# A change to a kernel

A Trainium2 kernel in raw Bass. Each change is traced through the code before it is run; then its result is given, and at the end why.

## The inputs

From the reference program:

~~~python
D_MODEL = 1024
BATCH = 1
SEQ = 256
DEPTH = 1
GRID_W = 64
CTX_LEN = 256
MLA_HEADS = 8
MLA_Q_RANK = 256
MLA_KV_RANK = 256
MLA_NOPE = 64
MLA_ROPE = 32
MLA_V = 64
MLA_SCALE = (MLA_NOPE + MLA_ROPE) ** -0.5
Q_BLOCK = 128
RET_HEADS = 4
RET_DK = 128
RET_DV = 128
RET_CHUNK = 128
D_FF = 2816
CONV_WIDTH = 3
ROPE_BASE = 10000.0
EPS = 1e-6
MLA_WIDTH = MLA_HEADS * MLA_V
RET_WIDTH = RET_HEADS * RET_DV
MIX_WIDTH = MLA_WIDTH + RET_WIDTH
IN_SIZES = (MLA_Q_RANK, MLA_KV_RANK, MLA_ROPE, RET_HEADS * RET_DK, RET_HEADS * RET_DK, RET_WIDTH, RET_WIDTH)
IN_SPLITS = tuple(int(v) for v in np.cumsum(IN_SIZES)[:-1])
IN_COLS = int(sum(IN_SIZES))
DEPTH_2 = 2
N_A_LAYERS = DEPTH_2 // 2
N_B_LAYERS = DEPTH_2 - N_A_LAYERS
CHUNK = 128
GMLP_WIDTH = 2 * D_MODEL
GMLP_GROUPS = 16
GMLP_GROUP_DIM = GMLP_WIDTH // GMLP_GROUPS
N_HEADS = 16
HEAD_DIM = D_MODEL // N_HEADS
FFN_HIDDEN = -(-8 * D_MODEL // (3 * 256)) * 256
_drawn_inputs = setup_inputs
def setup_inputs(seed=0):
    out = dict(first_inputs(seed))
    for name, value in second_inputs(seed + 1).items():
        if name != "x":
            out[name + "_2"] = value
    return out
def setup_inputs(seed=0):
    import zlib
    import numpy as np
    out = dict(_drawn_inputs(seed))
    spreads = {}
    factors = {'g_norm1': 8.0,
     'g_q': 8.0,
     'w_uq': 2.672,
     'g_kv': 8.0,
     'g_ret': 8.0,
     'g_norm2': 8.0,
     'conv_b': 8.0,
     'g_final': 2.728,
     'ada_b_2': 2.688,
     'pre_mix_g_2': 3.007,
     'post_ffn_g_2': 2.966,
     'a_b_in_2': 64.0,
     'a_ln_g_2': 56.347,
     'a_ln_b_2': 64.0,
     'kv_ada_b_2': 8.0,
     'kv_norm_g_2': 4.241,
     'k_norm_g_2': 8.0,
     'b_q_norm_g_2': 7.738,
     'post_mix_g_2': 5.688,
     'a_b_s_2': 7.993}
    for name, (base, spread) in spreads.items():
        noise = np.random.default_rng([zlib.crc32(name.encode()), seed]).standard_normal(out[name].shape)
        drawn = base * np.exp(spread * noise) if base else spread * noise
        out[name] = __import__('jax').numpy.asarray(drawn.astype(out[name].dtype))
    for name, factor in factors.items():
        out[name] = (out[name] * factor).astype(out[name].dtype)
    return out
~~~

## The kernel

This version passes the check below. Parts that the changes do not touch are left out, as marked.

~~~python
from contextlib import ExitStack
import numpy as np
import concourse.bass as bass
from concourse import mybir
ALU = mybir.AluOpType
ACT = mybir.ActivationFunctionType
AX = mybir.AxisListType
F32 = mybir.dt.float32
F32R = mybir.dt.float32r
P = 128
TOK = 256
NT = TOK // P
D = 1024
KD = D // P
EPS = 1e-6
# ... lines 16 to 21 left out
NFF = FF // P
# ... lines 23 to 28 left out
UNIT = 2048
RAW = 4
HALF = 512
CONST_PARTS = [("ident", 128), ("ones", 128), ("tri", 128), ("neg", 128), ("cos_r", 128),
               ("sin_r", 128), ("cos_m", 32), ("sin_m", 32), ("diff", 512)]
CONST_AT = {}
# ... lines 35 to 52 left out
    half = ROPE // 2
# ... lines 54 to 67 left out
COL = {}
# ... lines 69 to 75 left out
CKV = 544
# ... lines 77 to 87 left out
W_HOME = 2
def split_no(u):
    return u if u < W_HOME else u - 1 if u < W_UQ else u - 1 - len(DIRECT)
N_X, N_CTX, N_RET, N_FF0, N_MIX1, N_FF1, N_KV, N_MIX2, N_FOX, N_FF2 = range(10)
GROUPS = [
# ... lines 93 to 114 left out
EX_COLS = {"shift_scale": (0, 16), "gate_shift": (8, 16), "scale_gate": (0, 8)}
# ... lines 116 to 122 left out
R_X, R_CTX, R_C, R_RET, R_FF0, R_FIN, R_MIX1, R_LN, R_PM1, R_FF1, R_PF1, R_KV, R_KH, R_QH, R_PM2, R_FF2, R_PF2 = range(17)
R_W = [2, 2, 6, 8, 4, 4, 4, 2, 4, 4, 4, 4, 32, 32, 4, 4, 4]
R_AT = [sum(R_W[:r]) for r in range(len(R_W) + 1)]
SQ_N = [2, 2, 6, 0, 3, 3, 3, 0, 3, 3, 3, 3, 0, 0, 3, 3, 3]
SQ_BASE = [sum(SQ_N[:r]) for r in range(len(SQ_N) + 1)]
WHOLE = (R_C, R_RET, R_LN, R_KH, R_QH)
RT_N = [1 if r in WHOLE and r != R_RET else 2 for r in range(17)]
MS_STEP = {R_C: 1, R_RET: 2, R_LN: 4, R_KH: 5, R_QH: 6}
RT_BASE = [sum(RT_N[:r]) for r in range(len(RT_N) + 1)]
XN_N = [2, 0, 2, 3, 3, 3, 3, 0, 2, 3]
# ... lines 133 to 140 stand in the diff
        def sb(name, shape, dt=F32):
            return ctx.enter_context(nc.sbuf_tensor(name, shape, dt))
        def sem(name):
            return ctx.enter_context(nc.semaphore(name))
        con = sb("con", [P, CONST_W])
        col = sb("col", [P, 3 * P])
        raw = sb("raw", [P, RAW, UNIT])
        wh_at = nc.sbuf_base + (-nc.sbuf_base) % 32
        wh = sb("wh", [P, 2, UNIT], F32R)
        wl_at = nc.sbuf_base + (-nc.sbuf_base) % 32
        wl = sb("wl", [P, 2, UNIT], F32R)
        au = sb("au", [P, 2, UNIT])
        acc = sb("acc", [P, UNIT])
        x = sb("x", [P, NT, D])
        gate = sb("gate", [P, 2, D])
        postg = sb("postg", [P, D])
        hraw = sb("hraw", [P, 2, HALF])
# ... lines 158 to 165 stand in the diff
        ms = sb("ms", [P, 128])
        rt = sb("rt", [P, 128])
        rs = sb("rs", [P, 128])
        lg = sb("lg", [P, 4, 8])
        bns = sb("bns", [P, 8, 6])
        bna = sb("bna", [P, 8, 2])
        nmax = sb("nmax", [P, 32])
        psumr = sb("psumr", [P, 32])
        prec = sb("prec", [P, 32])
        credit = sb("credit", [P, 16])
        f_rows = sb("f_rows", [FH, TOK])
        bf = sb("bf", [P, FH])
# ... lines 178 to 181 left out
        ident_r = sb("ident_r", [P, P], F32R)
        neg_r = sb("neg_r", [P, P], F32R)
        KB = 1024
        sb("gap", [P, (864 - nc.sbuf_base) % KB // 4])
        h_at = nc.sbuf_base + (-nc.sbuf_base) % 32
        h_area = sb("h_area", [P, 16 * KB // 4])
        r_at = nc.sbuf_base + (-nc.sbuf_base) % 32
        r_area = sb("r_area", [P, 64 * KB // 4])
        def in_h(name, kb, shape, dt=F32):
            return nc.alloc_sbuf_tensor_at(name, shape, dt, offset=h_at + int(kb * KB))
        def in_r(name, kb, shape, dt=F32):
            return nc.alloc_sbuf_tensor_at(name, shape, dt, offset=r_at + int(kb * KB))
# ... lines 194 to 200 stand in the diff
                  + [in_r(f"mod1_b{k}", 32 + 4 * k, [P, 2 * HALF])[:, :] for k in range(4)]]
        w2_hi = in_r("w2_hi", 32, [P, 2 * CKV], F32R)
        w2_lo = in_r("w2_lo", 36.25, [P, 2 * CKV], F32R)
        ch = in_r("ch", 0, [P, KD, TOK], F32R)
        cl = in_r("cl", 8, [P, KD, TOK], F32R)
        cx = in_r("cx", 16, [P, NT, D])
        xn_c = in_r("xn_c", 24, [P, NT, D])
# ... lines 208 to 257 left out
        ps = ctx.enter_context(nc.psum_tensor("ps", [P, 8, HALF], F32))
        def const(name):
            at = CONST_AT[name]
            return con[:, at:at + dict(CONST_PARTS)[name]]
        ident, ones = const("ident"), const("ones")
# ... lines 263 to 268 left out
        def column(name, first=0, k=0):
            at = COL[(name, first)] + k
            return col[:, at:at + 1]
        def columns(name, k, n, first=0):
            at = COL[(name, first)] + k
            return col[:, at:at + n]
# ... lines 275 to 278 left out
        def bcast(ap, at, n):
            ap = ap.unsqueeze(at)
            shape = list(ap.shape)
            shape[at] = n
            return ap.broadcast_to(tuple(shape))
        in_c = sem("in_c")
# ... lines 285 to 294 stand in the diff
        in_x = sem("in_x")
        in_ctx = sem("in_ctx")
        in_small = sem("in_small")
        raw_loaded = [sem(f"raw_loaded{i}") for i in range(RAW)]
        au_loaded = [sem(f"au_loaded{i}") for i in range(2)]
        acc_zeroed = sem("acc_zeroed")
        acc_biased = sem("acc_biased")
        mod1_loaded = [[sem(f"mod1_loaded_{h}{k}") for k in range(KD)] for h in "ab"]
# ... lines 303 to 309 left out
        ex_done = sem("ex_done")
        ex_taken = sem("ex_taken")
        cols_turned = sem("cols_turned")
        cols_ready = sem("cols_ready")
# ... lines 314 to 326 stand in the diff
        ms_ready = sem("ms_ready")
        rt_ready = sem("rt_ready")
        xn_ready = sem("xn_ready")
        x_ready = sem("x_ready")
# ... lines 331 to 338 left out
        dve_step = sem("dve_step")
# ... lines 340 to 422 left out
        for c0 in (CKV + 512, CKV + 1024, CKV, CKV + 1536):
# ... lines 424 to 455 left out
        for g in range(10):
            if g < 3:
                w, bias, c0 = a["w_ada"][0], a["b_ada"][0], g * 2048
            elif g < 6:
                w, bias, c0 = a["ada_w_2"][0], a["ada_b_2"][0], (g - 3) * 2048
            elif g == 6:
                w, bias, c0 = a["kv_ada_w_2"], a["kv_ada_b_2"], 0
            else:
                w, bias, c0 = a["ada_w_2"][1], a["ada_b_2"][1], (g - 7) * 2048
            ada.append((w[:, c0:c0 + 2048], bias[c0:c0 + 2048].rearrange("(r c) -> r c", r=1)))
        taken = []
        block = ctx.enter_context(nc.Block())
        @block.vector
        def _(dve):
            steps = [0]
            def link(ins):
                steps[0] += 1
                ins.then_inc(dve_step, 1)
                dve.wait_ge(dve_step, steps[0])
            def lo_part(u, s, i=None):
# ... lines 476 to 478 left out
                nc.vector.tensor_tensor(wl[:, s % 2, 0:n], raw[:, u % RAW, 0:n], wh[:, s % 2, 0:n].bitcast(F32),
                                        ALU.subtract).then_inc(lo_done, 1)
            def ada_part(v):
                g, k = v // 8, v % 8
                dve.wait_ge(au_loaded[v % 2], 16 * (v // 2 - 3))
                at = (16 if g > 2 else 0) + k
# ... lines 485 to 488 left out
                nc.vector.scalar_tensor_tensor(acc[:, :], au[:, v % 2, :], cs[:, at:at + 1], acc[:, :],
                                               ALU.mult, ALU.add).then_inc(acc_step, 1)
# ... lines 491 to 494 left out
            def extract_columns(g):
# ... lines 496 to 506 left out
                elif kind == "gate_shift":
                    nc.vector.tensor_copy(mod[:, n, 1, :], ps[:, ba, 0:8]).then_inc(ex_taken, 1)
# ... lines 509 to 528 left out
            def front_low(u):
# ... lines 530 to 535 left out
                nc.vector.tensor_tensor(wl[:, s % 2, D:], raw[:, u % RAW, D:], wh[:, s % 2, D:].bitcast(F32),
                                        ALU.subtract).then_inc(lo_done, 1)
# ... lines 538 to 543 left out
            def front_second(u):
                s = split_no(u)
                dve.wait_ge(hi_done, s + 1)
                nc.vector.tensor_tensor(wl[:, s % 2, D:], raw[:, u % RAW, D:], wh[:, s % 2, D:].bitcast(F32),
                                        ALU.subtract).then_inc(lo_done, 1)
                taken.append(("w", u))
            def take(u, front=False):
                if u >= N_UNITS:
                    return
                if front:
                    front_low(u)
                elif u not in DIRECT:
                    lo_part(u, split_no(u))
                taken.append(("w", u))
                if u in EXTRACT_AFTER:
                    extract(EXTRACT_AFTER[u])
                for v in ADA_AFTER.get(u, ()):
                    ada_part(v)
            def loop_ada_part(g, j, i):
# ... lines 563 to 565 left out
                nc.vector.scalar_tensor_tensor(acc[:, :], au[:, j, :], cs[:, bass.ds(16 + j + 2 * i, 1)], acc[:, :],
                                               ALU.mult, ALU.add).then_inc(acc_step, 1)
            def rstd(r, scale, src=None):
                c0, c1 = R_AT[r], R_AT[r + 1]
                nc.vector.tensor_scalar(ms[:, c0:c1], ss[:, c0:c1] if src is None else src, scale, EPS, ALU.mult,
                                        ALU.add).then_inc(ms_ready, 1)
# ... lines 572 to 585 left out
            def evac_low(n, lo, hi, pairs):
                for j in pairs:
                    k = 2 * j + 1
                    dve.wait_ge(turned, 4 * TURN_NO[n] + 2 * (j // 2) + 2)
                    dve.wait_ge(t_lo, 8 * n + max(k - 3, 0))
                    at = (j % 2) * TOK
                    nc.vector.tensor_scalar(hraw[:, 1, at:at + TOK], ps[:, TURN_BANKS[n][2 * (j // 2) + 1], at:at + TOK],
                                            mod[:, n, 0, k:k + 1], mod[:, n, 1, k:k + 1], ALU.mult, ALU.add)\
                        .then_inc(d_raw, 1)
                    for side in range(2):
                        kk = 2 * j + side
                        dve.wait_ge(t_hi, 8 * n + kk + 1)
                        nc.vector.tensor_tensor(lo[:, kk, :], hraw[:, side, at:at + TOK], hi[:, kk, :].bitcast(F32),
                                                ALU.subtract).then_inc(t_lo, 1)
# ... lines 600 to 602 left out
            def residual(t, parts, slot, ready, bank):
                for i, cc in enumerate(parts):
                    dve.wait_ge(*ready[i])
                    link(nc.vector.tensor_tensor(xn[:, t, cc], acc_part(t, cc, bank), gate[:, slot, cc], ALU.mult))
                    nc.vector.tensor_tensor(x[:, t, cc], x[:, t, cc], xn[:, t, cc], ALU.add).then_inc(x_ready, 1)
            def normed_residual(t, parts, slot, r, bank):
                for i, cc in enumerate(parts):
                    dve.wait_ge(sq_done, SQ_BASE[r] + 1 + t + i)
                    ins = nc.vector.tensor_tensor(xn[:, t, cc], acc_part(t, cc, bank), gate[:, slot, cc], ALU.mult)
                link(ins)
                row_rstd(r, t)
                for cc in parts:
                    nc.vector.scalar_tensor_tensor(x[:, t, cc], xn[:, t, cc], rs_of(r, t), x[:, t, cc], ALU.mult,
                                                   ALU.add).then_inc(x_ready, 1)
            def both_rows(place, last_unit, slot, r, x_base, bank=0):
                if r is None:
                    residual(0, whole, slot, ((acc_done, 2 * place + 1),), bank)
                    residual(1, halves, slot, ((acc_done, 2 * place + 2), (w_used, split_no(last_unit) + 1)), bank)
                else:
                    normed_residual(0, whole, slot, r, bank)
# ... lines 623 to 697 stand in the diff
            nc.vector.tensor_scalar(lg[:, 0, :], lg[:, 1, :], -1.0, None, ALU.mult)
            link(nc.vector.tensor_scalar(lg[:, 2, :], lg[:, 1, :], -float(TOK), None, ALU.mult))
            for h in range(RH):
                link(nc.vector.tensor_scalar(mask[:, h, 0:2, :], diff, lg[:, 1, 4 + h:5 + h], None, ALU.mult))
                nc.vector.scalar_tensor_tensor(mask[:, h, 0:2, :], diff, lg[:, 0, h:h + 1], mask[:, h, 0:2, :],
                                               ALU.mult, ALU.min).then_inc(arg_ready, 1)
            take(4)
# ... lines 705 to 739 left out
            for t in range(4):
# ... lines 741 to 745 left out
                nc.vector.tensor_copy(qk_st[:, t % 2, :, NOPE:QK], bcast(kpe[:, t, :], 1, MLA_H)).then_inc(k_full, 1)
# ... lines 747 to 766 left out
            for t in range(NT):
                nc.vector.tensor_tensor(o[:, t, 0:HALF].rearrange("p (h c) -> p h c", h=MLA_H),
                                        ps[:, t, :].rearrange("p (h c) -> p h c", h=MLA_H),
                                        bcast(prec[:, t:16:2], 2, MLA_V), ALU.mult).then_inc(o_ready, 1)
# ... lines 771 to 937 left out
            for b, (before, after) in enumerate((((62, 63), ()), ((64, 65), (66, 67)), ((68, 69), (70, 71)),
# ... lines 939 to 946 left out
                for q in range(2):
                    bias = bcast(bc[:, nb % 4, :].rearrange("p (g t) -> p g t", g=4)[:, 2 * q:2 * q + 2, :], 2, NT)
# ... lines 949 to 970 left out
            def head_sums(sq, r, done):
# ... lines 972 to 975 left out
                c0, c1 = R_AT[r], R_AT[r + 1]
                nc.vector.tensor_scalar(ms[:, c0:c1], ss[:, c0:c1], 1.0 / FD, EPS, ALU.mult,
                                        ALU.add).then_inc(ms_ready, 1)
# ... lines 979 to 986 left out
            for t in range(NT):
                c = R_AT[R_KH] + t * FH
                nc.vector.tensor_tensor(ka[:, t, :, 0:FD], k_st[:, t, :].rearrange("p (h c) -> p h c", h=FH),
                                        bcast(rs[:, c:c + FH], 2, FD), ALU.mult).then_inc(k_scaled, 1)
# ... lines 991 to 1002 left out
            nc.vector.tensor_scalar(e1, e1, 1.0, None, ALU.add).then_inc(f_pre, 1)
# ... lines 1004 to 1006 left out
            nc.vector.tensor_tensor(ls, mn, ln, ALU.subtract).then_inc(ls_ready, 1)
# ... lines 1008 to 1040 left out
            def fox_half(half):
# ... lines 1042 to 1044 left out
                for t in range(NT):
                    sums = prec[:, 16 * half + t:16 * half + 16:2]
# ... lines 1047 to 1086 left out
        def _(act):
            def hi_part(u, i=None):
                if u >= N_UNITS or u in DIRECT:
                    return
                s, n = split_no(u), width(u)
                more = 0 if i is None else 4 * i
                act.wait_ge(raw_loaded[u % RAW], 32 * (u // RAW + 1) + 8 * more)
                if s >= 2:
                    act.wait_ge(w_used, s - 1 + more)
                nc.scalar.activation(wh[:, s % 2, 0:n], raw[:, u % RAW, 0:n], ACT.Copy).then_inc(hi_done, 1)
            def front_high(u):
# ... lines 1098 to 1102 left out
                nc.scalar.activation(wh[:, s % 2, 0:D], raw[:, u % RAW, 0:D], ACT.Copy).then_inc(hi_first, 1)
                nc.scalar.activation(wh[:, s % 2, D:], raw[:, u % RAW, D:], ACT.Copy).then_inc(hi_done, 1)
            def squares(r, pieces, sqj=junk, first=0):
                for j, src in enumerate(pieces, first):
                    c = R_AT[r] + j
                    if SQ_BASE[r] + j >= 1:
                        act.wait_ge(sq_done, SQ_BASE[r] + j)
                    n = src.shape[1]
                    nc.scalar.activation(sqj[:, 0:n], src, ACT.Square, accum_out=ss[:, c:c + 1]).then_inc(sq_done, 1)
            def root(r, c0=None, c1=None, step=0):
                if c0 is None:
                    c0, c1 = R_AT[r], R_AT[r + 1]
                act.wait_ge(ms_ready, MS_STEP[r] + step)
                nc.scalar.activation(rt[:, c0:c1], ms[:, c0:c1], ACT.Sqrt).then_inc(rt_ready, 1)
            def row_root(r, t, split=False):
                c = R_AT[r]
                if not split:
                    act.wait_ge(sq_done, SQ_BASE[r] + t + 1)
                    nc.scalar.activation(rt[:, c + t:c + t + 1], ss[:, c + t:c + t + 1], ACT.Sqrt, scale=1.0 / D,
                                         bias=eps[:, :]).then_inc(rt_ready, 1)
                else:
                    act.wait_ge(sq_done, SQ_BASE[r] + 3)
                    act.wait_ge(beta_ready, links[0])
                    nc.scalar.activation(rt[:, c + 1:c + 2], ss[:, c + 2:c + 3], ACT.Sqrt, scale=1.0 / D,
                                         bias=rt[:, c + 2:c + 3]).then_inc(rt_ready, 1)
            def row_squares(r, t, src, ready):
                parts = (slice(0, D),) if t == 0 else (slice(0, HALF), slice(HALF, D))
                for i, cc in enumerate(parts):
                    act.wait_ge(*ready[i])
                    squares(r, [src(t, cc)], junk, t + i)
                    if t == 1 and i == 0:
                        c = R_AT[r]
                        act.wait_ge(sq_done, SQ_BASE[r] + 2)
                        nc.scalar.activation(rt[:, c + 2:c + 3], ss[:, c + 1:c + 2], ACT.Identity, scale=1.0 / D,
                                             bias=eps[:, :]).then_inc(beta_ready, 1)
# ... lines 1138 to 1154 left out
            def root_table():
                nc.scalar.activation(credit[:, used[0]:used[0] + 1], ident[:, 0:1], ACT.Sqrt)
                used[0] += 1
            def evac_high(n, hi, pairs):
                for j in pairs:
                    k = 2 * j
                    act.wait_ge(turned, 4 * TURN_NO[n] + 2 * (j // 2) + 1)
                    act.wait_ge(t_lo, 8 * n + max(k - 3, 0))
                    at = (j % 2) * TOK
                    nc.scalar.activation(hraw[:, 0, at:at + TOK], ps[:, TURN_BANKS[n][2 * (j // 2)], at:at + TOK],
                                         ACT.Identity, scale=mod[:, n, 0, k:k + 1], bias=mod[:, n, 1, k:k + 1])\
                        .then_inc(t_raw, 1)
                    act.wait_ge(t_raw, 4 * n + j + 1)
# ... lines 1168 to 1225 stand in the diff
            act.wait_ge(in_small, 16 * 4)
            nc.scalar.activation(lg[:, 1, :], lg[:, 3, :], ACT.Exp).then_inc(lg_exp, 1)
            hi_part(3)
            act.wait_ge(latents, 1)
            for t in range(4):
# ... lines 1231 to 1235 left out
            hi_part(4)
            def masks(h):
# ... lines 1238 to 1241 left out
                nc.scalar.activation(mask[:, h, 2:4, :], diff, ACT.Exp, scale=lg[:, 0, h:h + 1],
                                     bias=lg[:, 2, h:h + 1])
                nc.scalar.activation(mt[:, h % 2], diff, ACT.Exp, scale=lg[:, 1, 4 + h:5 + h],
                                     bias=lg[:, 2, 4 + h:5 + h]).then_inc(mask_exp, 1)
# ... lines 1246 to 1279 left out
            for t in range(NT):
                for part, (h0, h1) in enumerate(((0, 5), (5, 8))):
                    act.wait_ge(q_proj, 2 * t + part + 1)
                    nc.scalar.activation(qk_st[:, t, h0:h1, :],
                                         ps[:, 4 + 2 * t + part, 0:(h1 - h0) * QK].rearrange("p (h c) -> p h c",
                                                                                              h=h1 - h0),
                                         ACT.Copy).then_inc(q_evac, 1)
# ... lines 1287 to 1291 left out
            def turn_keys(t):
                for half in range(2):
                    act.wait_ge(k_turned, 2 * t + half + 1)
                    nc.scalar.activation(kt_m[:, 4 * half:4 * half + 4, t * P:(t + 1) * P],
                                         ps[0:QK, 2 * (t % 2) + half, :].rearrange("p (h c) -> p h c", h=4),
                                         ACT.Copy).then_inc(kt_ready, 1)
            for t in range(4):
                for half in range(2):
# ... lines 1300 to 1305 left out
                    nc.scalar.activation(qk_st[:, t % 2, 4 * half:4 * half + 4, 0:NOPE], src[:, :, 0:NOPE],
                                         ACT.Copy).then_inc(k_evac, 1)
# ... lines 1308 to 1310 left out
            def copy_probs(it):
# ... lines 1312 to 1314 left out
                nc.scalar.activation(prob_t[:, 1, :], ps[:, 7, :], ACT.Copy).then_inc(pt_act, 1)
            for it in range(2 * MLA_H):
# ... lines 1317 to 1319 left out
                nc.scalar.activation(prob[:, it % 2, :], ps[:, SCORE_BANKS[it % 4], :], ACT.Exp,
                                     bias=nmax[:, it:it + 1], accum_out=psumr[:, it:it + 1]).then_inc(p_ready, 1)
# ... lines 1322 to 1324 left out
            for q in range(6):
                act.wait_ge(r_turned, q + 1)
                if q < 2:
                    dst = rqt[:, 2 * q:2 * q + 2, :]
                    src = ps[:, 4 + q, :].rearrange("p (h t) -> p h t", h=2)
                    nc.scalar.activation(dst, src, ACT.Copy).then_inc(rt_evac, 1)
# ... lines 1331 to 1349 left out
            def ffn(f):
# ... lines 1351 to 1359 left out
                def first_step(pp, i=None):
                    more = 0 if i is None else 4 * i
                    c, bank = pp % 2, 4 + pp % 4
                    if f == 0:
                        up_wait(pp, i)
                        act.wait_ge(hid_pool, pp - 1 + CREDIT + more)
                        for half in range(2):
                            nc.scalar.activation(hu[:, c, half, :], ps[:, bank, half * TOK:(half + 1) * TOK],
                                                 ACT.Identity, scale=at_("conv_w", 0, 44 + half * NFF + pp, i),
                                                 bias=at_("conv_b", 0, half * NFF + pp, i)).then_inc(conv_base, 1)
# ... lines 1370 to 1378 left out
                def high_step(pp, i=None):
# ... lines 1380 to 1385 left out
                    nc.scalar.activation(dst, hid[:, pp % 2:pp % 2 + 1, :], ACT.Copy).then_inc(gh_done, 1)
# ... lines 1387 to 1428 left out
            for b, (before, after) in enumerate((((62, 63), ()), ((64, 65), (66, 67)), ((68, 69), (70, 71)),
# ... lines 1430 to 1437 left out
                nc.scalar.activation(yh[:, b % 2], yr[:, :, :], ACT.Copy).then_inc(yh_ready, 1)
# ... lines 1439 to 1463 left out
            nc.scalar.activation(f_rows[:, :], ps[0:FH, 4, 0:TOK], ACT.Copy).then_inc(f_copied, 1)
# ... lines 1465 to 1493 left out
            def fox_copy(h):
# ... lines 1495 to 1497 left out
                nc.scalar.activation(prob_ft[:, 1, :], ps[:, 7, 0:384], ACT.Copy).then_inc(fpt_act, 1)
            for h in range(FH):
# ... lines 1500 to 1502 left out
                for t in range(NT):
                    lo_, hi_ = (0, P) if t == 0 else (P, 3 * P)
                    nc.scalar.activation(prob_f[:, h % 2, lo_:hi_], ps[:, fox_bank(h), lo_:hi_], ACT.Exp,
                                         bias=nmax[:, 2 * h + t:2 * h + t + 1],
# ... lines 1507 to 1523 left out
        def _(pe):
# ... lines 1525 to 1534 left out
            def turn(n, src):
                for t in range(NT):
                    for b in range(4):
                        pe.wait_ge(xn_ready, XN_BASE[n] + 1 + (t if XN_N[n] == 2 or b < 2 else 2 * t))
                        for q in range(2):
                            k = 4 * (b // 2) + b % 2 + 2 * q
                            at = q * TOK + t * P
# ... lines 1542 to 1545 left out
            def column_products(g, j0, j1):
                c0, c1 = EX_COLS[GROUPS[g][0]]
# ... lines 1548 to 1553 left out
            def turn_heads_half(n, src, half):
                if half == 1:
                    pe.wait_ge(t_raw, 4 * n + 2)
                    pe.wait_ge(d_raw, 4 * n + 2)
                for t in range(NT):
                    if n == N_CTX:
                        pe.wait_ge(xnc_ready, t + 1)
                    elif half == 1 or n == N_X:
                        pe.wait_ge(xn_ready, XN_BASE[n] + 1 + t)
                    for b in (2 * half, 2 * half + 1):
                        for q in range(2):
                            k = 4 * half + b % 2 + 2 * q
                            at = q * TOK + t * P
                            ins = nc.tensor.transpose(ps[:, TURN_BANKS[n][b], at:at + P], src[:, t, k * P:(k + 1) * P],
                                                      ident)
                        if t == 1:
                            ins.then_inc(turned, 1)
# ... lines 1571 to 1629 left out
                        pe.wait_ge(ex_taken, e + 1)
                    q = q0 + h
                    nc.tensor.matmul(ps[:, bank, :], ones, acc[:, q * HALF:(q + 1) * HALF], start=True, stop=True)\
                        .then_inc(ex_done, 1)
# ... lines 1634 to 1673 stand in the diff
                if u == W_HOME:
                    pe.wait_ge(w2_lo_done, 1)
                    return (w2_hi[:, :].rearrange("p (k c) -> p k c", c=CKV),
                            w2_lo[:, :].rearrange("p (k c) -> p k c", c=CKV))
                return unit(u, CKV)
            def latent_part(u, tiles, kks=range(3)):
                w_hi, w_lo = latent_weights(u)
                for kk in kks:
                    k = 3 * u + kk
                    if k >= KD:
                        break
                    first, last = k == 0, k == KD - 1
                    pe.wait_ge(t_lo, 8 * (N_X if tiles is lat else N_CTX) + k + 1)
                    for hi, lo, t in tiles:
                        tt = slice(t * P, (t + 1) * P)
                        if tiles is lat:
                            three(ps[:, 6, t * 256:(t + 1) * 256], hi[:, k, tt], lo[:, k, tt], w_hi[:, kk, 0:256],
                                  w_lo[:, kk, 0:256], first and t == 0, last)
                        bank = t if tiles is lat else (7, 4)[t]
                        ins = three(ps[:, bank, 0:CKV - 256], hi[:, k, tt], lo[:, k, tt], w_hi[:, kk, 256:],
                                    w_lo[:, kk, 256:], first, last)
                if tiles is con_:
                    ins.then_inc(w_used if u < W_HOME else latents, 1)
            for k in range(KD):
                mod1_product(0, k)
                if k == 4:
                    pe.wait_ge(in_rows, 16 * (sum(len(r) for r in VEC_TILES) - FIRST_ROWS))
# ... lines 1701 to 1721 stand in the diff
            pe.wait_ge(d_raw, 4 * N_X + 4)
            latent_part(0, con_)
            latent_part(1, con_)
            latent_part(W_HOME, con_)
            for u, tiles, banks, freed in ((3, lat + con_, (0, 2, 3, 5), 3), (5, lat + con_, (1, 4, 6, 7), 10),
                                           (7, lat, (0, 2), 12), (9, lat, (3, 5), 14)):
# ... lines 1728 to 1759 left out
            for t in range(NT):
# ... lines 1761 to 1763 left out
                for h in range(MLA_H):
                    at = (h % 2) * TOK + t * P
# ... lines 1766 to 2060 left out
            def fox_scores(h):
                bank = fox_bank(h)
                held = [j for j in range(h) if fox_bank(j) == bank]
                if held:
                    pe.wait_ge(fp_ready, 2 * held[-1] + 2)
# ... lines 2066 to 2072 left out
                nc.tensor.matmul(ps[:, bank, 0:P], qt_f[:, h, 0:P], kt_f[:, h, 0:P], start=True, stop=False,
                                 skip_group_check=True)
                nc.tensor.matmul(ps[:, bank, P:3 * P], qt_f[:, h, P:2 * P], kt_f[:, h, :], start=False, stop=False,
                                 skip_group_check=True)
                own = ps[:, bank, :].rearrange("p (a c) -> p a c", a=2)[:, :, 0:P]
                nc.tensor.matmul(own, ident_r[:, :], bcast(neg_r[:, :], 1, 2), start=False, stop=True,
                                 skip_group_check=True).then_inc(fs_done, 1)
# ... lines 2080 to 2121 left out
        def _(pool):
            steps = [0]
            def link(ins):
                steps[0] += 1
                ins.then_inc(pool_step, 1)
                pool.wait_ge(pool_step, steps[0])
# ... lines 2128 to 2162 left out
            nc.gpsimd.tensor_copy(ident_r[:, :], ident).then_inc(neg_ready, 1)
# ... lines 2164 to 2237 left out
        def _(sp):
            def send(u):
# ... lines 2240 to 2242 left out
                if u >= RAW:
                    q = u - RAW
                    if q == W_UQ:
                        sp.wait_ge(q_proj, 4)
                    elif q == W_UKV:
                        sp.wait_ge(kv_proj, 8)
                    elif q == W_HOME:
                        sp.wait_ge(w2_lo_done, 1)
                    else:
                        sp.wait_ge(lo_done, split_no(q) + 1)
# ... lines 2253 to 2256 left out
                else:
                    chunks = src.shape[1]
                    dst = dst.rearrange("p (k c) -> p k c", k=chunks)
                    for part in (slice(0, chunks // 2), slice(chunks // 2, chunks)):
                        sp.dma_start(dst[:, part], src[:, part])\
                            .then_inc(raw_loaded[u % RAW], 16)
            def send_up(f, slot, b, h):
                dst = raw[:, slot, :].rearrange("p (k s c) -> p k s c", k=4, s=2)
                src = pair_blocks(up_w[f], b, h)
                for s in range(2):
                    sp.dma_start(dst[:, :, s], src[:, :, s]).then_inc(raw_loaded[slot], 16)
            def send_ada(v):
# ... lines 2269 to 2275 stand in the diff
                sp.dma_start(au[:, v % 2, :], ada[v // 8][0][k * P:(k + 1) * P, :]).then_inc(au_loaded[v % 2], 16)
            def send_rows(t, first, last):
                r = sum(n for _, _, n in VEC_TILES[t][:first])
                for name, at, n in VEC_TILES[t][first:last]:
                    v = a[name]
# ... lines 2281 to 2284 left out
                    sp.dma_start(vrow[r:r + n, t, :], v[at:at + n * P].rearrange("(r c) -> r c", c=P))\
                        .then_inc(in_c if name in ("c", "c_ctx", "c_2") else in_rows, 16)
                    r += n
            def send_chunk(half, k):
                w = ada[0][0].rearrange("(k p) (s h n) -> k p s h n", p=P, s=2, h=2)
                sp.dma_start(mod1_w[half][k].rearrange("p (s n) -> p s n", s=2), w[k, :, :, half, :])\
                    .then_inc(mod1_loaded[half][k], 16)
            send_rows(0, 0, FIRST_ROWS)
            sp.dma_start(con[:, 0:P], a["shape_consts"][:, 0:P]).then_inc(in_ident, 16)
            for k in range(5):
                send_chunk(0, k)
# ... lines 2296 to 2310 stand in the diff
            sp.dma_start(con[:, P:], a["shape_consts"][:, P:]).then_inc(in_const, 16)
            send_ada(8)
            send_ada(9)
            k = 0
            loops = {UP[f] + 2: f for f in range(3)}
            while k < len(taken):
                kind, n = taken[k]
                if kind == "w" and n in loops:
                    f = loops[n]
                    assert taken[k:k + 16] == [("w", n + j) for j in range(16)]
                    u0 = n + RAW
                    with sp.Fori(0, 4) as i:
                        for j in range(4):
                            sp.wait_ge(lo_done, split_no(n + j) + 1 + 4 * i)
                            send_up(f, (u0 + j) % RAW, 3 + j // 2 + 2 * i, j % 2)
                            if f in LOOP_GROUP and j < 2:
                                v = 8 * LOOP_GROUP[f] + j
                                sp.wait_ge(acc_step, v - 9 + 2 * i)
# ... lines 2329 to 2340 left out
            for i, (t, cc) in enumerate(((0, slice(0, D)), (1, slice(0, HALF)), (1, slice(HALF, D)))):
                sp.wait_ge(x_ready, X_PF2 + i + 1)
                sp.dma_start(out[0, t * P:(t + 1) * P, cc], x[:, t, cc]).then_inc(out_sent, 16)
            sp.wait_ge(out_sent, 48)
# ... lines 2345 to 2365 left out
~~~

## The check

Each version is built for the chip and then run in the instruction-level simulator with its race detector on. The run must end, and the outputs must be finite and agree with the reference within bounds. A version can fail by a data race, a semaphore race, a deadlock, NaN or inf, wrong values, a read of memory that it has not written, or a refusal by the build. The simulator fills memory that was never written with NaN and refuses most reads of bytes that still belong to an earlier tile.

## Change 1, to the kernel above

~~~diff
--- before.py
+++ after.py
@@ -133,8 +133,6 @@
 XN_BASE = [sum(XN_N[:n]) for n in range(len(XN_N) + 1)]
 X_FF0, X_FIN, X_END, X_PM1, X_PF1, X_PM2, X_PF2 = (3 * i for i in range(7))
 FIRST_ROWS = 3
-SPLIT = ((1, 2, 3, 4, 5, 6), (2, 4, 6))
-SPLIT_PLACE = ((0, 1, 2, 3, 0, 1), (2, 3, 2))
 def build(nc, a, out):
     ctx = ExitStack()
     with ctx:
@@ -158,8 +156,6 @@
         eps = sb("eps", [P, 1])
         junk = hraw[:, :, :].rearrange("p a c -> p (a c)")
         cs = sb("cs", [P, 24])
-        cs4 = sb("cs4", [P, KD, 4], F32R)
-        cs0 = sb("cs0", [P, 4])
         modf = sb("modf", [P, 2, 16, 2])
         mod = sb("mod", [P, 10, 2, KD])
         ss = sb("ss", [P, 128])
@@ -194,7 +190,6 @@
         hh = in_h("hh", 0, [P, KD, TOK], F32R)
         hl = in_h("hl", 8, [P, KD, TOK], F32R)
         xn = in_r("xn", 52, [P, NT, D])
-        m1 = [in_r("m1_a", 48, [4, 2 * HALF]), in_r("m1_b", 60, [4, 2 * HALF])]
         mod1_w = [[place(f"mod1_a{k}", kb, [P, 2 * HALF])[:, :] for k, (place, kb) in
                    enumerate([(in_h, 4 * j) for j in range(4)] + [(in_r, 4 * j) for j in range(4)])],
                   [au[:, k // 2, (k % 2) * D:(k % 2 + 1) * D] for k in range(4)]
@@ -285,10 +280,7 @@
         in_ident = sem("in_ident")
         in_const = sem("in_const")
         c_cols = sem("c_cols")
-        cs_low = sem("cs_low")
-        m_hi = sem("m_hi")
-        m_lo = sem("m_lo")
-        cs0_zero = sem("cs0_zero")
+        eps_ready = sem("eps_ready")
         xnc_ready = sem("xnc_ready")
         d_raw = sem("d_raw")
         in_rows = sem("in_rows")
@@ -314,13 +306,9 @@
         cs_ready = sem("cs_ready")
         mod1_used = sem("mod1_used")
         mod1_ready = sem("mod1_ready")
-        m1_act = sem("m1_act")
-        m1_dve = sem("m1_dve")
         w2_hi_done = sem("w2_hi_done")
         w2_lo_done = sem("w2_lo_done")
         latents = sem("latents")
-        m1_sum = sem("m1_sum")
-        m1_turned = sem("m1_turned")
         lg_exp = sem("lg_exp")
         lg_ready = sem("lg_ready")
         sq_done = sem("sq_done")
@@ -623,75 +611,49 @@
                     normed_residual(1, halves, slot, r, bank)
                 dve.wait_ge(x_ready, x_base + 3)
             nc.vector.memset(nmax[:, :], 0.0).then_inc(hid_dve, CREDIT)
-            nc.vector.memset(eps[:, :], EPS)
-            nc.vector.memset(cs0[:, :], 0.0).then_inc(cs0_zero, 1)
+            nc.vector.memset(eps[:, :], EPS).then_inc(eps_ready, 1)
             nc.vector.memset(mod[:, N_RET, 0, 0:4], 1.0)
             nc.vector.memset(mod[:, N_RET, 1, :], 0.0)
             nc.vector.memset(mod[:, N_FOX, 0, :], 1.0)
             link(nc.vector.memset(mod[:, N_FOX, 1, :], 0.0))
-            dve.wait_ge(cs_ready, 3)
-            nc.vector.tensor_tensor(cs4[:, :, 2:4], cs[:, 0:16].rearrange("p (j k) -> p k j", j=2),
-                                    cs4[:, :, 0:2].bitcast(F32), ALU.subtract).then_inc(cs_low, 1)
-            def split_place(half, i):
-                at = SPLIT_PLACE[half][i]
-                return at // 2, slice((at % 2) * D, (at % 2 + 1) * D)
-            def mod1_low(half, i):
-                slot, cc = split_place(half, i)
-                dve.wait_ge(m_hi, half * len(SPLIT[0]) + i + 1)
-                nc.vector.tensor_tensor(wl[:, slot, cc], mod1_w[half][SPLIT[half][i]],
-                                        wh[:, slot, cc].bitcast(F32), ALU.subtract).then_inc(m_lo, 1)
             def mod1_columns(half):
-                dve.wait_ge(m1_turned, half + 1)
-                m1t = ps[:, 2 * half, 0:32].rearrange("p (s k j) -> p s k j", s=2, j=4)
+                dve.wait_ge(mod1_used, KD * half + KD)
+                sums = ps[:, 2 * half, 0:16].rearrange("p (s k j) -> p s k j", s=2, j=2)
                 bias = columns("b_ada", 0, 16).rearrange("p (s k) -> p s k", s=2)[:, :, 4 * half:4 * half + 4]
-                parts = [modf[:, j, 0:8, :].rearrange("p (s k) j -> p s k j", s=2) for j in range(2)]
-                link(nc.vector.tensor_tensor(parts[0], m1t[:, :, :, 2:4], bcast(bias, 3, 2), ALU.add))
-                link(nc.vector.tensor_tensor(parts[1], m1t[:, :, :, 0:2], parts[0], ALU.add))
+                link(nc.vector.tensor_tensor(modf[:, half, 0:8, :].rearrange("p (s k) j -> p s k j", s=2), sums,
+                                             bcast(bias, 3, 2), ALU.add))
                 for j, n in ((0, N_X), (1, N_CTX)):
-                    nc.vector.tensor_copy(mod[:, n, 1, 4 * half:4 * half + 4], modf[:, 1, 0:4, j])
-                    ins = nc.vector.scalar_tensor_tensor(mod[:, n, 0, 4 * half:4 * half + 4], modf[:, 1, 4:8, j], 1.0,
+                    nc.vector.tensor_copy(mod[:, n, 1, 4 * half:4 * half + 4], modf[:, half, 0:4, j])
+                    ins = nc.vector.scalar_tensor_tensor(mod[:, n, 0, 4 * half:4 * half + 4], modf[:, half, 4:8, j], 1.0,
                                                          columns("g_norm1", 4 * half, 4), ALU.add, ALU.mult)
                 ins.then_inc(mod1_ready, 1)
                 dve.wait_ge(mod1_ready, half + 1)
-            def mod1_copy(half):
-                dve.wait_ge(m1_sum, 2 * half + 2)
-                nc.vector.tensor_copy(m1[half][0:4, HALF:], ps[0:4, 2 * half + 1, :]).then_inc(m1_dve, 1)
-            for i in range(4):
-                mod1_low(0, i)
             dve.wait_ge(cols_turned, 3)
             for t, rows in enumerate(VEC_ROWS):
                 ins = nc.vector.tensor_copy(col[:, t * P:t * P + rows], ps[:, 7, t * P:t * P + rows])
             ins.then_inc(cols_ready, 1)
-            mod1_low(0, 4)
-            mod1_low(0, 5)
             dve.wait_ge(cols_ready, 1)
             nc.vector.tensor_copy(mod[:, N_RET, 0, 4:8], columns("g_ret", 0, 4))
-            mod1_copy(0)
-            mod1_columns(0)
             for t in range(NT):
                 normalise(R_X, t, whole)
-            mod1_low(1, 0)
+            mod1_columns(0)
+            evac_low(N_X, hl, hh, (0,))
             take(0)
-            evac_low(N_X, hl, hh, (0,))
-            mod1_low(1, 1)
             evac_low(N_X, hl, hh, (1,))
-            mod1_low(1, 2)
-            mod1_copy(1)
+            take(1)
             mod1_columns(1)
-            take(1)
-            evac_low(N_X, hl, hh, (2,))
+            evac_low(N_X, hl, hh, (2, 3))
+            dve.wait_ge(w2_hi_done, 1)
+            nc.vector.tensor_tensor(w2_lo[:, :], raw[:, W_HOME, 0:2 * CKV], w2_hi[:, :].bitcast(F32), ALU.subtract)\
+                .then_inc(w2_lo_done, 1)
+            taken.append(("w", W_HOME))
             for t in range(NT):
                 row_rstd(R_CTX, t)
                 nc.vector.tensor_scalar(xn_c[:, t, :], cx[:, t, :], rs_of(R_CTX, t), None, ALU.mult)\
                     .then_inc(xnc_ready, 1)
-            evac_low(N_X, hl, hh, (3,))
-            dve.wait_ge(w2_hi_done, 1)
-            nc.vector.tensor_tensor(w2_lo[:, :], raw[:, W_HOME, 0:2 * CKV], w2_hi[:, :].bitcast(F32), ALU.subtract)\
-                .then_inc(w2_lo_done, 1)
-            taken.append(("w", W_HOME))
+            evac_low(N_CTX, cl, ch, range(4))
             for v in ADA_AFTER[W_HOME]:
                 ada_part(v)
-            evac_low(N_CTX, cl, ch, range(4))
             take(3)
             dve.wait_ge(in_const, 16)
             dve.wait_ge(lg_exp, 1)
@@ -1168,58 +1130,29 @@
                     nc.scalar.activation(hi[:, k, :], hraw[:, 0, at:at + TOK], ACT.Copy).then_inc(t_hi, 1)
                     act.wait_ge(d_raw, 4 * n + j + 1)
                     nc.scalar.activation(hi[:, k + 1, :], hraw[:, 1, at:at + TOK], ACT.Copy).then_inc(t_hi, 1)
-            def mod1_high(half, i):
-                k, at = SPLIT[half][i], SPLIT_PLACE[half][i]
-                act.wait_ge(mod1_loaded[half][k], 16)
-                held = [(h, j) for h in range(half + 1) for j in range(len(SPLIT[h]) if h < half else i)
-                        if SPLIT_PLACE[h][j] == at]
-                if held:
-                    h, j = held[-1]
-                    act.wait_ge(mod1_used, (KD - 1) * h + SPLIT[h][j] + 1)
-                nc.scalar.activation(wh[:, at // 2, (at % 2) * D:(at % 2 + 1) * D], mod1_w[half][k], ACT.Copy)\
-                    .then_inc(m_hi, 1)
-            def mod1_copy(half):
-                act.wait_ge(m1_sum, 2 * half + 1)
-                nc.scalar.activation(m1[half][0:4, 0:HALF], ps[0:4, 2 * half, :], ACT.Copy).then_inc(m1_act, 1)
             act.wait_ge(in_ident, 16)
             nc.scalar.activation(credit[:, 15:16], ident[:, 0:1], ACT.Silu)
             act.wait_ge(c_cols, 1)
             nc.scalar.activation(cs[:, :], ps[:, 6, 0:24], ACT.Silu).then_inc(cs_ready, 1)
-            act.wait_ge(cs_ready, 1)
-            nc.scalar.activation(cs4[:, :, 0:2], cs[:, 0:16].rearrange("p (j k) -> p k j", j=2), ACT.Copy)\
-                .then_inc(cs_ready, 1)
-            act.wait_ge(cs0_zero, 1)
-            nc.scalar.activation(cs0[:, 0:2], cs[:, 0:16:8], ACT.Copy).then_inc(cs_ready, 1)
+            act.wait_ge(eps_ready, 1)
             root_table()
-            for i in range(6):
-                mod1_high(0, i)
             act.wait_ge(in_x, 16)
-            squares(R_X, [x[:, 0, :]], xn[:, 0, :])
-            mod1_copy(0)
-            squares(R_X, [x[:, 1, :]], xn[:, 0, :], 1)
             for t in range(NT):
+                squares(R_X, [x[:, t, :]], xn[:, 0, :], t)
                 row_root(R_X, t)
-            mod1_high(1, 0)
-            act.wait_ge(mod1_used, SPLIT[0][-1] + 1)
-            hi_part(0)
             act.wait_ge(mod1_ready, 1)
             evac_high(N_X, hh, (0,))
-            mod1_high(1, 1)
+            hi_part(0)
             evac_high(N_X, hh, (1,))
-            mod1_high(1, 2)
-            mod1_copy(1)
-            act.wait_ge(mod1_used, KD - 1 + SPLIT[1][-1] + 1)
             hi_part(1)
-            act.wait_ge(in_ctx, 16)
-            squares(R_CTX, [cx[:, 0, :]], xn_c[:, 0, :])
             act.wait_ge(mod1_ready, 2)
-            evac_high(N_X, hh, (2,))
-            squares(R_CTX, [cx[:, 1, :]], xn_c[:, 0, :], 1)
-            for t in range(NT):
-                row_root(R_CTX, t)
-            evac_high(N_X, hh, (3,))
+            evac_high(N_X, hh, (2, 3))
             act.wait_ge(raw_loaded[W_HOME], 32)
             nc.scalar.activation(w2_hi[:, :], raw[:, W_HOME, 0:2 * CKV], ACT.Copy).then_inc(w2_hi_done, 1)
+            act.wait_ge(in_ctx, 16)
+            for t in range(NT):
+                squares(R_CTX, [cx[:, t, :]], xn_c[:, 0, :], t)
+                row_root(R_CTX, t)
             evac_high(N_CTX, ch, range(4))
             def take_evac(out_, src, fn=ACT.Copy):
                 nc.scalar.activation(out_, src, fn).then_inc(evac, 1)
@@ -1634,40 +1567,14 @@
             pe.wait_ge(in_ident, 16)
             pe.wait_ge(in_c, 16 * FIRST_ROWS)
             nc.tensor.transpose(ps[:, 6, 0:24], vrow[0:24, 0, :], ident[0:24, 0:24]).then_inc(c_cols, 1)
-            pe.wait_ge(cs_ready, 3)
+            pe.wait_ge(cs_ready, 1)
             def mod1_product(half, k):
-                if k in SPLIT[half]:
-                    i = SPLIT[half].index(k)
-                    slot, c0 = SPLIT_PLACE[half][i] // 2, (SPLIT_PLACE[half][i] % 2) * D
-                    pe.wait_ge(cs_low, 1)
-                    pe.wait_ge(m_lo, half * len(SPLIT[0]) + i + 1)
-                    for q in range(2):
-                        qc = slice(c0 + q * HALF, c0 + (q + 1) * HALF)
-                        nc.tensor.matmul(ps[0:4, 2 * half + q, :], cs4[:, k, :], wh[:, slot, qc], start=False,
-                                         stop=False, skip_group_check=True)
-                        ins = nc.tensor.matmul(ps[0:2, 2 * half + q, :], cs4[:, k, 0:2], wl[:, slot, qc], start=False,
-                                               stop=False, skip_group_check=True)
-                else:
-                    pe.wait_ge(mod1_loaded[half][k], 16)
-                    for q in range(2):
-                        w = mod1_w[half][k][:, q * HALF:(q + 1) * HALF]
-                        if k == 0:
-                            ins = nc.tensor.matmul(ps[0:4, 2 * half + q, :], cs0[:, :], w, start=True, stop=False,
-                                                   skip_group_check=True)
-                        else:
-                            ins = nc.tensor.matmul(ps[0:2, 2 * half + q, :], cs[:, k:k + 9:8], w, start=False,
-                                                   stop=k == KD - 1, skip_group_check=True)
-                        if k == KD - 1:
-                            ins.then_inc(m1_sum, 1)
-                if k < KD - 1:
-                    ins.then_inc(mod1_used, 1)
-            def mod1_turn(half):
-                pe.wait_ge(m1_act, half + 1)
-                pe.wait_ge(m1_dve, half + 1)
+                pe.wait_ge(mod1_loaded[half][k], 16)
                 for c in range(8):
-                    ins = nc.tensor.transpose(ps[:, 2 * half, 4 * c:4 * c + 4], m1[half][0:4, c * P:(c + 1) * P],
-                                              ident[0:4, 0:4])
-                ins.then_inc(m1_turned, 1)
+                    ins = nc.tensor.matmul(ps[:, 2 * half, 2 * c:2 * c + 2], mod1_w[half][k][:, c * P:(c + 1) * P],
+                                           cs[:, k:k + 9:8], start=k == 0 and c == 0, stop=k == KD - 1,
+                                           skip_group_check=True)
+                ins.then_inc(mod1_used, 1)
             lat = [(hh, hl, t) for t in range(NT)]
             con_ = [(ch, cl, t) for t in range(NT)]
             def latent_weights(u):
@@ -1701,21 +1608,25 @@
                     for t, n in enumerate(VEC_ROWS):
                         nc.tensor.transpose(ps[:, 7, t * P:t * P + n], vrow[0:n, t, :], ident[0:n, 0:n])\
                             .then_inc(cols_turned, 1)
-            mod1_turn(0)
+            turn_heads_half(N_X, xn, 0)
             mod1_product(1, 0)
             mod1_product(1, 1)
-            turn_heads_half(N_X, xn, 0)
-            for k in range(2, KD):
-                mod1_product(1, k)
-            turn_heads_half(N_X, xn, 1)
             pe.wait_ge(mod1_ready, 1)
             latent_part(0, lat, (0,))
-            mod1_turn(1)
-            latent_part(0, lat, (1, 2))
-            latent_part(1, lat)
+            mod1_product(1, 2)
+            mod1_product(1, 3)
+            latent_part(0, lat, (1,))
+            mod1_product(1, 4)
+            turn_heads_half(N_X, xn, 1)
+            latent_part(0, lat, (2,))
+            mod1_product(1, 5)
+            latent_part(1, lat, (0,))
+            mod1_product(1, 6)
+            mod1_product(1, 7)
+            latent_part(1, lat, (1, 2))
+            latent_part(W_HOME, lat)
             pe.wait_ge(mod1_ready, 2)
             turn_heads_half(N_CTX, xn_c, 0)
-            latent_part(W_HOME, lat)
             turn_heads_half(N_CTX, xn_c, 1)
             pe.wait_ge(cols_ready, 1)
             pe.wait_ge(t_raw, 4 * N_X + 4)
@@ -2269,7 +2180,7 @@
                 if v >= 80 or v // 8 in LOOP_GROUP.values():
                     return
                 if v < 10:
-                    sp.wait_ge(mod1_used, KD - 1 + 2 * (v - 8) + 2)
+                    sp.wait_ge(mod1_used, KD + 2 * (v - 8) + 2)
                 else:
                     sp.wait_ge(acc_step, v - 9)
                 k = v % 8
@@ -2296,15 +2207,15 @@
             send_rows(0, FIRST_ROWS, len(VEC_TILES[0]))
             for t in (1, 2):
                 send_rows(t, 0, len(VEC_TILES[t]))
+            sp.dma_start(x[:, :, :], a["x"][0].rearrange("(t p) d -> p t d", p=P)).then_inc(in_x, 16)
             for k in range(5, KD):
                 send_chunk(0, k)
-            sp.dma_start(x[:, :, :], a["x"][0].rearrange("(t p) d -> p t d", p=P)).then_inc(in_x, 16)
-            send_chunk(1, 0)
-            send_chunk(1, 1)
             send(0)
-            for k in range(2, KD):
+            for k in range(6):
                 send_chunk(1, k)
             send(1)
+            send_chunk(1, 6)
+            send_chunk(1, 7)
             sp.dma_start(cx[:, :, :], a["ctx"][0].rearrange("(t p) d -> p t d", p=P)).then_inc(in_ctx, 16)
             send(2)
             send(3)
~~~

### Trace

1. Hunks, in order.
 - SPLIT tables, `cs4`, `cs0`, `m1` and the semaphores `cs_low`, `m_hi`, `m_lo`, `cs0_zero`, `m1_*` are removed; `eps_ready` is new.
 - DVE: eps memset signals `eps_ready`; `mod1_columns` reads `ps[:, 2*half, 0:16]` after `mod1_used`; normalise, take, evac_low, w2_lo and the ctx rows are reordered.
 - ACT: the mod1 split is gone; squares and `row_root` sit in one loop for R_X and one for R_CTX; hi_part and evac_high are reordered.
 - PE: `mod1_product` makes 8 matmuls of N=2 into bank 0 or 2; the latent parts interleave with it.
 - SP: `send_ada` threshold changes; x, the chunks and units 0 and 1 are reordered.

2. Does the new product compute the right thing? `mod1_w[half][k][:, c*P:(c+1)*P]` is stationary [128,128] fp32, and `cs[:, k:k+9:8]` is moving [128,2]. Columns are 0,8 at k=0, 3,11 at k=3 and 7,15 at k=7. Output column 2c+j, with c=4s+kk, matches `"p (s k j) -> p s k j", s=2, j=2`. `bcast(bias, 3, 2)` has shape [P,2,4,2], which matches. The layout is right.

3. Does accumulation in one bank survive? Only k=0, c=0 has `start=True`. By the Trainium skill's PSUM page, that clears the bits of the whole 2 KiB bank over the written quadrants. Then c=1..7 at k=0 overwrite and k=1..7 add. Half 1 does the same in bank 2, with no second start. The sums are complete.

4. Counts of `mod1_used`: each product now increments once, so half 0 ends at 8 and half 1 at 16. `mod1_columns` waits for 8 and 16. `send_ada(8)` waits for 8+0+2=10, after products (1,0) and (1,1), whose chunks fill `au[:, 0]`. `send_ada(9)` waits for 12, covering chunks 2 and 3 in `au[:, 1]`. These agree.

5. Are overlaid bytes freed in time? hh/hl at h 0..16 KiB lie over `mod1_a0..3`. ACT waits `mod1_ready` 1 before evac_high, and DVE has run `mod1_columns(0)` before evac_low. w2_hi at r 32..36.25 KiB and w2_lo at 36.25..40.5 KiB lie over the later half-1 chunks. ACT waits `mod1_ready` 2 first, and DVE waits `mod1_used` 16 inside `mod1_columns(1)`. ch/cl at r 0..16 lie over `mod1_a4..7`, used up long before. Ordered.

6. Banks on PE: `latent_part(0, lat, (0,))` writes banks 6, 0 and 1. Bank 0 was read by DVE before `mod1_ready` 1, which PE awaits; bank 6 was read by the Silu before `cs_ready` 1. Bank 2 keeps half 1 until product (1,7). TURN_BANKS is left out, so its entries are not judged.

7. Can the interleaving hang? PE needs `t_lo` 1 and unit 0's split. ACT does evac_high(0), then hi_part(0); DVE does evac_low(0), then take(0). Next PE runs (1,2), (1,3), latent k=1 and (1,4), then turns half 1 after `t_raw` 2 and `d_raw` 2, which evacuations j=0,1 give. `latent_part(1, lat, (0,))` needs `t_lo` 4 and unit 1, supplied after evac pair 1. Products (1,6) and (1,7) have no engine dependency and raise `mod1_used` to 16, releasing columns(1) and pairs 2,3. Then k=4,5 are served, and w2_lo before W_HOME. No cycle appears in the printed waits.

8. `eps_ready`: the memset increments it, ACT waits for 1, and `row_root` reads `eps` as bias afterward. `col` is awaited through `cols_ready` before b_ada and g_norm1 are read. Both close.

9. The squares' dump buffer. The new loop is:
 `squares(R_X, [x[:, t, :]], xn[:, 0, :], t)`, then `row_root(R_X, t)`.
 Here t=0 dumps 1024 squares in `xn[:, 0, :]`, and `row_root` waits `sq_done` 1 and raises `rt_ready`. At t=1, ACT dumps in `xn[:, 0, :]` again, not in row 1. The removed order issued both squares before the first `row_root`, so the first `rt_ready` came after both dumps had been counted. Does anything now hold DVE's row-0 write until the second dump is over?

10. The same pair for ctx has its writer printed. ACT runs squares(cx row 0) into `xn_c[:, 0, :]`, row_root(0), squares(cx row 1) into `xn_c[:, 0, :]`, row_root(1). DVE runs `row_rstd(R_CTX, 0)`, then `nc.vector.tensor_scalar(xn_c[:, t, :], cx[:, t, :], rs_of(R_CTX, t), ...)` with t=0, writing `xn_c[:, 0, :]`. ACT's root 0 permits that write, while its second Square, waiting only `sq_done >= SQ_BASE[R_CTX] + 1`, writes the same 4 KiB per partition. ACT has no wait on DVE between the two rows.

11. Could `row_rstd` wait for the second square? Its body is left out. RT_N is 2 for R_X and R_CTX, so roots are counted row by row. `normed_residual` also calls `row_rstd(r, t)` row by row, row 0 before row 1's product. A wait for row t's own root is what these printed counts fit; it gives `rt_ready` of row 0 only, which precedes the second dump. The Trainium skill's overview says engines run in parallel and order only through semaphores. So the two writes of row 0 are unordered, and PE's transposes of row 0, released by `xn_ready` or `xnc_ready`, can also read beside the dump.

12. Timing at R_X: after root 0, ACT spends about a microsecond on the second Square while DVE needs only a reciprocal before writing row 0. The overlap is likely, not merely formal. If the dump landed last, row 0 would hold squares of row 1, but the unordered access comes first.

13. Weighing: the arithmetic, PSUM bits, semaphore counts and overlays close. The dump into row 0 after row 0's root is released stands, twice, and is met first at `xn[:, 0, :]`. The only doubt is the unseen body of `row_rstd` and `normalise`. The forecast is a data race between ACT's second Square and DVE's first normalised row.

Verdict before the run: it fails with a data race (chance of passing: 17 in 100).

### Result

The version failed with a data race.

~~~text
RaceCondition: Single-core race (core 0)
WRITE(xn_51) without proper synchronization with prior op WRITE(xn_51) which is Activation instruction #6, but this WRITE is only synchronized with Activation instructions through #5.
Prior Instruction I-1978 : ACT Activation wait:S[sq_done]>=1 out=[dt.float32@xn_51_set:[[2048, 128], [1, 1024]], dt.float32@ss_set+1:[[128, 128], [1, 1]]] in=[dt.float32@x_set+1024:[[2048, 128], [1, 1024]], 0, 1, 0] func=ActivationFunctionType.Square  update:S[sq_done]++1
Current Instruction I-138 : DVE TensorScalarPtr wait:S[dve_step]>=2 out=[dt.float32@xn_51_set:[[2048, 128], [1, 1024]]] in=[dt.float32@x_set:[[2048, 128], [1, 1024]], dt.float32@rs_set:[[128, 128], [1, 1]]] op0=AluOpType.mult reverse0=False op1=AluOpType.bypass reverse1=False apply_transpose=False is_tensor_scalar_addr=False is_scalar_tensor_tensor=False is_tensor_tensor_scan=False negate_second_output=False  update:S[xn_ready]++1
~~~

## Trying a fix

Steps 9 to 11 found this fault. Prior I-1978, Activation #6, is the second Square, x_set+1024 into xn_51 row 0; current I-138 is DVE's normalised row 0, covered only through #5. A repair must issue both dumps before root 0, also for xn_c, without claiming unseen bytes.

~~~diff
--- before.py
+++ after.py
@@ -1140,4 +1140,5 @@
             for t in range(NT):
                 squares(R_X, [x[:, t, :]], xn[:, 0, :], t)
+            for t in range(NT):
                 row_root(R_X, t)
             act.wait_ge(mod1_ready, 1)
@@ -1153,4 +1154,5 @@
             for t in range(NT):
                 squares(R_CTX, [cx[:, t, :]], xn_c[:, 0, :], t)
+            for t in range(NT):
                 row_root(R_CTX, t)
             evac_high(N_CTX, ch, range(4))
~~~

Both Squares now precede the first root in ACT's order, as in the kernel that passed, so DVE's write of row 0 follows both dumps. Every semaphore receives the same increments and no buffer moves. ACT waits on nothing from DVE between the squares and roots, so no cycle arises. The remaining risk is a second fault in the reordered evacuations or left-out bank tables, which the early stop could have hidden; the printed waits show none. Chance of passing: 87 in 100.

The patched version passed the check.

The run confirms that both dumps now end ahead of DVE's row 0; the patched version was not run on a chip. It cures the fault. It gives up the row-by-row order: root 0 waits behind the second Square. "must issue both dumps before root 0" is too strong: if the square of row t were dumped into row t, each dump would precede the root that releases DVE's write of that row, and the row-by-row order could stay. The `xn_c` hunk rests on the left-out `row_rstd`, and no run tested it alone.

## Why change 1 failed

An engine's signal covers nothing that stands after it in its own queue. The Trainium skill's PSUM page gives ScalarE a strict FIFO queue; in the passing kernel both Squares stood before the first `row_root`, so any `rt_ready` came after both dumps. After change 1 root 0 stands between them, and DVE's write of row 0, released by that root, is not ordered with the second dump into the same row.

A chip would be exposed too: the two engines run in parallel there, and no wait orders the two writes. Not run on a chip.

The trace in hindsight. The verdict before the run was right. Step 9 found the place by comparing the old and new order of Square and root, and steps 10 and 11 decided it. Recounted, the numbers hold: thresholds 10 and 12 for `send_ada`, `t_lo` 4 for unit 1, and 36.25 and 40.5 KiB for the `w2` parts.

Step 11 rested on the left-out bodies of `row_rstd` and `normalise`. The message settles that doubt for R_X only. Step 6 left TURN_BANKS open, and the patched version shows no bank conflict in the simulator. The like fault that step 10 traced in `xn_c` was never reported by a run; the patch reorders that loop as well.

To carry over. When work on two rows is regrouped from "all squares, then all roots" to row by row, check every scratch destination that an engine released by the first row's signal also reads or writes: that signal no longer covers the second row's dump.
